# Transformer trunk: gated delta-rule mixing, feed-forward layers and forgetting attention

A Trainium2 kernel in Tile, and a series of changes to it. Each change is traced through the code, then its result is given.

The kernel keeps activations as eight feature blocks of 128 partitions by 512 tokens and streams weights through `land` (DMA into `wf`) and `halve` (a high and a low F32R part). Projections accumulate on the tensor engine in single-bank PSUM tiles (`prj` 3, `mid` 2, `sm` 2, `ob` 1), and the scalar and vector engines empty those banks. The Python code first runs as generator tasks that record instructions in a `Plan`; each `yield` names what to wait for, such as signals, ready times or banks. `ordered` then lists the recorded groups by planned start, and they are issued in that order. Tile adds the semaphores and gives each tile its slot at its first write, so slot counts per tag and the planned order on each engine decide whether the kernel can be built.

## The inputs

The reference program's inputs, by name, type and shape:

~~~text
x: float32 [1, 512, 1024]
pre_mix_norm: float32 [2, 1024]
post_mix_norm: float32 [2, 1024]
pre_ffn_norm: float32 [2, 1024]
post_ffn_norm: float32 [2, 1024]
w_ffn_in: float32 [2, 1024, 5632]
w_ffn_out: float32 [2, 2816, 1024]
gdn_w_in: float32 [1, 1024, 4112]
gdn_conv: float32 [1, 4, 3072]
gdn_a_log: float32 [1, 8]
gdn_dt_bias: float32 [1, 8]
gdn_out_norm: float32 [1, 128]
gdn_w_out: float32 [1, 1024, 1024]
kv_norm: float32 [1024]
w_kv: float32 [1024, 2064]
b_forget: float32 [16]
fox_w_q: float32 [1, 1024, 1024]
fox_w_o: float32 [1, 1024, 1024]
~~~

## The kernel

This version passes the check below. Parts that the changes do not touch are left out, as marked.

~~~python
from contextlib import ExitStack
import numpy as np
import concourse.bass as bass
import concourse.tile as tile
from concourse import mybir
from concourse._compat import with_exitstack
from concourse.tensor_handle import DRamTensorHandle, PSumTensorHandle, SBTensorHandle
F32 = mybir.dt.float32
F32R = mybir.dt.float32r
BF16 = mybir.dt.bfloat16
AF = mybir.ActivationFunctionType
ALU = mybir.AluOpType
AX = mybir.AxisListType
P = 128
T = 512
D = 1024
KT = D // P
NC = T // P
GH = 8
FH = 16
DFF = 2816
FT = DFF // P
EPS = 1e-6
NEG = -1e30
ORDERED = {mybir.EngineType.PE, mybir.EngineType.DVE, mybir.EngineType.Activation, mybir.EngineType.Pool,
           mybir.EngineType.SP}
SLACK = 0.1
NEVER = 1e9
class Tile:
    def __init__(self, tag, index, pool, shape, dt, name, kw):
        self.tag, self.index, self.name, self.tile = tag, index, name, None
        self.before, self.last, self.cells, self.uses, self.first = None, None, {}, [], None
        space = str(pool.space)
        handle = PSumTensorHandle if bass.MemoryType.PSUM in space else DRamTensorHandle if bass.MemoryType.DRAM in space else SBTensorHandle
        self.proto = handle(name, shape, dt).ap()
        self.make = lambda: pool.tile(shape, dt, name=name, **kw)
    def real(self):
        if self.tile is None:
            self.tile = self.make()
        return self.tile
class View:
    def __init__(self, tensor, steps, proto):
        self.tensor, self.steps, self.proto = tensor, steps, proto
    def __getattr__(self, name):
        if name in ("rearrange", "bitcast", "unsqueeze", "broadcast_to"):
            return lambda *a, **k: View(self.tensor, (*self.steps, (name, a, k)), getattr(self.proto, name)(*a, **k))
        return getattr(self.proto, name)
    def __getitem__(self, key):
        return View(self.tensor, (*self.steps, ("__getitem__", (key,), {})), self.proto[key])
    def real(self):
        v = self.tensor.real()
        for name, a, k in self.steps:
            v = getattr(v, name)(*a, **k)
        return v
    def cells(self):
        (row, n), *dims = self.proto.ap
        key = (self.proto.offset, self.proto.ap, self.proto.dtype)
        if key not in CELLS:
            b = 2 if self.proto.dtype == BF16 else 4
            at = np.zeros(1, int) + self.proto.offset % row
            for step, count in dims:
                at = (at[:, None] + step * np.arange(count)[None]).reshape(-1)
            cols = np.unique(at * b // 128)
            p0 = self.proto.offset // row
            CELLS[key] = [(q, int(c)) for q in range(p0 // 32, (p0 + n - 1) // 32 + 1) for c in cols]
        return CELLS[key]
CELLS = {}
class Item:
    def __init__(self, eng, call, op, args, kw, plan):
        self.eng, self.call, self.op, self.args, self.kw = eng, call, op, args, kw
        self.on = "SP" if op == "dma_start" else eng
        self.busy, self.late, self.shares, self.outs, self.ins, self.grid = plan.noted
        self.step = plan.step
    def issue(self):
        real = lambda v: v.real() if isinstance(v, View) else v
        self.call(*[real(v) for v in self.args], **{k: real(v) for k, v in self.kw.items()})
class Group:
    def __init__(self, index, item):
        self.index, self.on, self.items, self.busy = index, item.on, [item], item.busy
        self.late, self.shares, self.grid = item.late, item.shares, item.grid
        self.before, self.after = {}, {}
def change(old, new):
    if None in (old, new) or old == new:
        return 0.0
    return 0.09 if new[0] and not old[0] else 0.05 if old[1:] != new[1:] else 0.0
class Plan:
    def __init__(self):
        self.free = dict.fromkeys(("PE", "DVE", "ACT", "POOL", "SP"), 0.0)
        self.written, self.read = {}, {}
        self.base, self.tags, self.bufs, self.held = {}, {}, {}, set()
        self.shared, self.finish, self.grid = [], 0.0, None
        self.items, self.step = [], 0
    def now(self):
        return self.free["PE"]
    def idle_until(self, t):
        self.free["PE"] = max(self.free["PE"], t)
    def engine(self, eng, name):
        plan = self
        class Planned:
            def __getattr__(self, op):
                def emit(*args, **kw):
                    plan.note(name, op, args, kw)
                    plan.items.append(Item(name, getattr(eng, op), op, args, kw, plan))
                return emit
        return Planned()
    def tile(self, tag, bufs, pool, shape, dt, name):
        names = self.tags.setdefault(tag or name, [])
        self.bufs[tag or name] = bufs
        assert len(names) < bufs or names[-bufs].name not in self.held, (tag, names[-bufs].name)
        at = 0.0
        t = Tile(tag or name, len(names), pool, shape, dt, name, dict(tag=tag, bufs=bufs) if tag else {})
        if len(names) >= bufs:
            old = names[-bufs].name
# ... lines 114 to 121 left out
    def parts(ap):
        row, *dims = ap.ap
        lo = ap.offset % row[0] if row[0] else ap.offset
        hi = lo + sum(max(0, step) * (n - 1) for step, n in dims)
        return range(lo // P, hi // P + 1)
    def hold(self, t, on=True):
        (self.held.add if on else self.held.discard)(t.tensor.name)
    def drop(self, t):
        self.read[t.tensor.name] = {0: 0.0}
    def slot(self, tag):
# ... lines 132 to 135 left out
        old = names[-bufs].name
        if not self.read.get(old) or old in self.held:
            return NEVER
        return max(v for d in (self.written, self.read) for v in d.get(old, {}).values())
    def ready(self, *aps):
        t = 0.0
        for ap in aps:
            name = ap.tensor.name
            d = self.written.get(name, {})
            t = max([t, self.base.get(name, 0.0)] + [d.get(i, 0.0) for i in self.parts(ap)])
        return t
    def cost(self, eng, op, out, ins, kw):
        n = 1
        for d in out.shape[1:]:
            n *= d
        psum = any(bass.MemoryType.PSUM in str(a.space) for a in ins)
        if eng == "SP" or op == "dma_start":
            return n * 4 * out.shape[0] / 380e3, 2.0 if eng == "SP" else 5.0
        if eng == "PE":
            w = ins[0]
            rows, cols = w.shape[0], out.shape[0]
            if w.dtype == F32R:
                t = max(0.109, n / 2400 + 0.0135)
            elif w.dtype == BF16:
                t = n / 2400 + 0.01
            elif op == "transpose":
                t = 0.109
            elif rows <= 32:
                t = 0.026
            elif rows <= 64:
                t = 0.117
            elif cols == 64:
                t = 0.112 * n / P
            else:
                t = 2 * max(0.111, n / 1200)
            self.grid = (w.dtype == F32R, rows <= 32, rows <= 64, cols <= 64)
            return t, 0.2
        if eng == "ACT":
            m = 1
            for d in ins[0].shape[1:]:
                m *= d
            t = (m + (172 if psum else 224)) / 1200
            if not isinstance(kw.get("scale", 1.0), float):
                t += 0.09
            if kw.get("accum_out") is not None:
                t += 0.19
            return t, 0.06
# ... lines 183 to 197 left out
    def note(self, eng, op, args, kw):
# ... lines 199 to 238 left out
        self.noted = (busy, late, shares, outs, ins, self.grid if op in ("matmul", "transpose") else None)
def groups_of(items):
    groups = []
    tables = [None, [], []]
# ... lines 243 to 252 left out
        def after(other, lat):
            if other is not g:
                follow[other] = max(follow.get(other, -1.0), lat)
# ... lines 256 to 293 left out
    return groups
def listed(groups, key, backward=False):
    fore, aft = ("after", "before") if backward else ("before", "after")
    need = {g: len(getattr(g, fore)) for g in groups}
    est = dict.fromkeys(groups, 0.0)
    engines = ("PE", "DVE", "ACT", "POOL", "SP")
    avail = {e: [] for e in engines}
    for g in groups:
        if not need[g]:
            avail[g.on].append(g)
    free = dict.fromkeys(engines, 0.0)
    start, shared, grid = {}, [], None
    while True:
        best = None
        for e in engines:
            if avail[e]:
                at = max(free[e], min(est[g] for g in avail[e]))
                if best is None or at < best[0]:
                    best = (at, e)
        if best is None:
            break
        at, e = best
        can = [g for g in avail[e] if est[g] <= at + 1e-9]
        g = min(can, key=lambda g: (key[g], g.index))
        if e == "PE" and g.grid != grid:
            same = [o for o in can if o.grid == grid and key[o] < key[g] + STAY]
            if same:
                g = min(same, key=lambda g: (key[g], g.index))
        avail[e].remove(g)
        if g.shares:
            for a, b in shared:
                if a < at + g.busy and b > at:
                    at = b
        start[g] = at
        end = at + g.busy
        if g.grid is not None:
            end += change(g.grid, grid) if backward else change(grid, g.grid)
            grid = g.grid
        free[e] = end
        if g.shares:
            shared = sorted([x for x in shared if x[1] > best[0] - 1] + [(at, end)])
        for o, lat in getattr(g, aft).items():
            need[o] -= 1
            est[o] = max(est[o], at if lat < -1 else end + lat)
            if not need[o]:
                avail[o.on].append(o)
    assert len(start) == len(groups)
    return start
def ordered(items):
    groups = groups_of(items)
    key = {g: g.index for g in groups}
    best = None
    for _ in range(ROUNDS):
        start = listed(groups, key)
        span = max(start[g] + g.busy for g in groups)
        if best is None or span < best[0]:
            best = (span, start)
        LOG.append(span)
        back = listed(groups, {g: -(start[g] + g.busy) for g in groups}, True)
        key = {g: -(back[g] + g.busy) for g in groups}
    start = best[1]
    return sorted(groups, key=lambda g: (start[g], g.index)), start
ROUNDS = 4
STAY = 0.0
LOG = []
@with_exitstack
def trunk(
    ctx: ExitStack,
    tc: tile.TileContext,
    xT: bass.AP,
# ... lines 364 to 366 left out
    heads: bass.AP,
    w_small: bass.AP,
    w_gdn: bass.AP,
    w_gdn_out: bass.AP,
# ... lines 371 to 379 left out
):
    nc = tc.nc
    plan = Plan()
    PE, DVE, ACT, POOL, SP = (
# ... lines 384 to 386 left out
    def pool(name, bufs=1, **kw):
        return ctx.enter_context(tc.tile_pool(name=name, bufs=bufs, **kw))
# ... lines 389 to 398 left out
    def nm(s):
        counter[0] += 1
        return f"{s}_{counter[0]}"
    def t2(tag, bufs, dt=F32, p=None):
        return plan.tile(tag, bufs, (p or kpool), [P, T], dt, nm(tag))
    def a_tile():
        return t2("a", 8, p=apool)
    def w_tile():
        return t2("w", 8)
    def h_pair(dt=F32R):
        return plan.tile("h", 8, hpool, [P, 2, T], dt, nm("h"))
    def b_pair(dt=F32R):
        return plan.tile("b", 23, bpool, [P, 2, T], dt, nm("b"))
    def small(shape, tag, bufs, dt=F32):
        return plan.tile(tag, bufs, spool, shape, dt, nm(tag))
    def bank(tag, bufs):
        return plan.tile(tag, bufs, psum, [P, T], F32, nm(tag))
    def prj():
        return bank("prj", 3)
    def mid():
        return bank("mid", 2)
    def sm():
        return bank("sm", 2)
    def obank():
        return bank("ob", 1)
    def f(ap):
        return ap.bitcast(F32)
    def ck(c, n=P):
        return slice(c * n, (c + 1) * n)
    cst_sb = plan.tile(None, 1, const, [P, 2, P], F32, "cst_sb")
# ... lines 429 to 431 left out
    gains_sb = plan.tile(None, 1, const, [P, gains.shape[1]], F32, "gains_sb")
    heads_sb = plan.tile(None, 1, const, [P, 32], F32, "heads_sb")
    conv_sb = plan.tile(None, 1, const, [P, 24, 4], F32, "conv_sb")
    def gain(i, kt):
        return gains_sb[:, i * KT + kt : i * KT + kt + 1]
    PRE_MIX, POST_MIX, PRE_FFN, POST_FFN, KVN = 0, 2, 4, 6, 8
    onorm = gains_sb[:, 9 * KT : 9 * KT + 1]
    identb = plan.tile(None, 1, const, [P, P], BF16, "identb")
    negb = plan.tile(None, 1, const, [P, P], BF16, "negb")
    negq = plan.tile(None, 1, const, [P, P], BF16, "negq")
    SLR = plan.tile(None, 1, const, [P, P], F32R, "SLR")
    ones = plan.tile(None, 1, const, [P, P], F32, "ones")
    mhalf = plan.tile(None, 1, const, [P, NC], F32, "mhalf")
    phalf = plan.tile(None, 1, const, [P, NC], F32, "phalf")
    junk0 = plan.tile(None, 1, const, [P, 1], F32, "junk0")
# ... lines 447 to 449 left out
    def signal(name, after=0.0):
        signals[name] = max(plan.now(), current[0][5], plan.finish)
    def spawn(gen, prio=0.0):
        tasks.append([prio, len(tasks), plan.now(), gen, (), 0.0])
# ... lines 454 to 499 left out
    def land(pieces=1):
        i = len(landed)
        src, n, _, cols, _, _ = seq[i]
        t = plan.tile("wf", 4, wpool, [P, KT, P], F32, nm("wf"))
        landed.append(t)
        step = n // pieces
        return [lambda k=k: SP.dma_start(out=t[:, k : k + step, :cols], in_=src[:, k : k + step])
                for k in range(0, n, step)]
    def halve(pieces=1, act=ACT, dve=None):
        i = len(ready)
        _, n, eng, cols, thin, ahead = seq[i]
        t = landed[i]
        if ahead:
            hi, lo = (b_pair().rearrange("p a (b c) -> p (a b) c", c=P) for _ in range(2))
        else:
            hi = plan.tile("wh", 4, wpool, [P, KT, P], F32R, nm("wh"))
            ring.append(i)
        if ahead:
            ready.append((hi, lo))
        elif not thin:
            lo = plan.tile("wl", 4, wpool, [P, KT, P], F32R, nm("wl"))
            ready.append((hi[:, :, :cols], lo[:, :, :cols]))
        else:
            lo = hi[:, :, cols:]
            ready.append(hi[:, :, : 2 * cols])
        landed[i] = None
        left[i] = n * T
        index[hi.tensor.name] = i
        step = n // pieces
        def piece(k):
            a, h, l = (w[:, k : k + step, :cols] for w in (t, hi, lo))
            act.activation(h, a, AF.Copy)
            (dve or eng).tensor_tensor(out=l, in0=a, in1=f(h), op=ALU.subtract)
        return [lambda k=k: piece(k) for k in range(0, n, step)]
    left = {}
    ring = []
    def landing():
        while len(landed) < min(used[0] + 5 + AHEAD, len(ready) + 4, len(seq)):
            for go in land():
                go()
# ... lines 540 to 558 left out
    def calm(x=0.3):
        return lambda: plan.free["DVE"] - x
    def unit():
        i = used[0]
        used[0] += 1
        while len(ready) <= i:
            next_halves()
        landing()
        return ready[i]
    def spent(hi, n):
        i = index[hi.tensor.name]
        left[i] -= n
        if not left[i]:
            signals[f"left{i}"] = plan.now()
    MM = 0.216
    def product(ps, w, k, xp, first, last, tok=slice(0, T)):
        hi, lo = w
        PE.matmul(ps, lhsT=hi[:, k], rhs=xp[:, 0, tok], start=first, stop=False)
        PE.matmul(ps, lhsT=lo[:, k], rhs=xp[:, 0, tok], start=False, stop=False)
        PE.matmul(ps, lhsT=hi[:, k], rhs=xp[:, 1, tok], start=False, stop=last)
        spent(hi, tok.stop - tok.start)
    def thin_product(ps, w, k, xp):
        for i in range(2):
            PE.matmul(ps[0:32], lhsT=w[:, k], rhs=xp[:, i], start=k == 0 and i == 0, stop=k == KT - 1 and i == 1)
        spent(w, T)
    def products(ps, w, h, n=KT, first=True, last=True, tok=slice(0, T)):
        for k in range(n):
            yield (max(plan.base[ps.tensor.name], plan.ready(w[0][:, k], w[1][:, k], h[k][:, 0, tok], h[k][:, 1, tok])),)
            product(ps, w, k, h[k], first and k == 0, last and k == n - 1, tok)
    def split(pair, src):
        ACT.activation(pair[:, 0], src, AF.Copy)
        DVE.tensor_tensor(out=pair[:, 1], in0=src, in1=f(pair[:, 0]), op=ALU.subtract)
    HALF = (slice(0, T // 2), slice(T // 2, T))
    def accumulate(acc, src, k, tok, act=ACT, dve=DVE):
        sq = w_tile() if k else acc
        act.activation(sq[:, tok], src, AF.Square)
        if k:
            dve.tensor_tensor(out=acc[:, tok], in0=acc[:, tok], in1=sq[:, tok], op=ALU.add)
    def token_sums(ps, src, chunks):
        for c in chunks:
            PE.matmul(ps[:, c : c + 1], lhsT=src[:, ck(c)], rhs=ones[:, 0:1], start=True, stop=True)
    def token_rsqrt(acc, tok, r, use):
        cs = range(tok.start // P, tok.stop // P)
        sl = slice(cs[0], cs[-1] + 1)
        yield ("#sm", plan.ready(acc[:, tok]))
        ps = sm()
        token_sums(ps, acc, cs)
        m = small([P, NC], "tokr", 4)
        DVE.tensor_scalar(out=m[:, sl], in0=ps[:, sl], scalar1=1.0 / D, scalar2=EPS, op0=ALU.mult, op1=ALU.add)
        POOL.tensor_tensor(out=r[:, sl], in0=m[:, sl], in1=mhalf[:, sl], op=ALU.pow)
        yield ("done", "#mid")
        ps = mid()
        for c in cs:
            PE.transpose(ps[:, ck(c)], r[:, c : c + 1].broadcast_to([P, P]), ident)
        use(ps[:, tok])
    def halves_of(x, k, sets, hs, tok, act=ACT, dve=DVE):
        for (g, _), h in zip(sets, hs):
            hi, lo, src = h[k][:, 0, tok], h[k][:, 1, tok], x[k][:, tok]
            act.activation(hi, src, AF.Copy, scale=gain(g, k))
            dve.scalar_tensor_tensor(out=lo, in0=src, scalar=gain(g, k), in1=f(hi), op0=ALU.mult, op1=ALU.subtract)
    class Norm:
        def __init__(self, name, sets):
            self.name, self.sets = name, sets
            self.h = [[alloc() for _ in range(KT)] for _, alloc in sets]
            self.acc, self.rs, self.r = w_tile(), w_tile(), small([P, NC], "tokn", 2)
        def factor(self, i, tok):
            def use(ps):
                ACT.activation(self.rs[:, tok], ps, AF.Copy)
            yield from token_rsqrt(self.acc, tok, self.r, use)
            signal(f"{self.name}.rs{i}")
    def boundary(i, x, mix, acc, g, norm):
        tok = HALF[i]
        r = small([P, NC], "tokp", 2)
        banks = []
        yield from token_rsqrt(acc, tok, r, banks.append)
        plan.hold(banks[0])
        for k in range(KT + 1):
# ... lines 636 to 659 left out
    def mix_tiles():
        pairs = [b_pair(F32) for _ in range(KT // 2)]
        return [pairs[o // 2][:, o % 2] for o in range(KT)]
    def parts(n):
        return [range(k, min(k + KT, n)) for k in range(0, n, KT)]
    def out_products(ops, g, wait, x, norm_of, mix=None):
# ... lines 666 to 692 left out
        for o in range(early, KT - TAIL):
            yield ("#ob",) if wait and o == early else ("#prj",)
            ps = obank() if wait and o == early else prj()
            for r in parts(nk):
                yield from products(ps, unit(), ops[r[0] :], len(r), r[0] == 0, r[-1] == nk - 1)
# ... lines 698 to 709 left out
    TAIL = 3
    AHEAD = 3
    def add(w, eng, n=KT, cols=P, thin=False, ahead=False):
        seq.append((w, n, eng, cols, thin, ahead))
    def out_units(w, k0, nk, eng, tail=True):
        def one(o, e=None):
            for r in parts(nk):
                add(w[o][:, k0 + r[0] : k0 + r[-1] + 1], e or eng(), len(r))
        for o in range(KT - TAIL if tail else KT):
            one(o)
        if tail:
            for o in range(KT - TAIL, KT):
                one(o, DVE)
    def first_units(norm):
        ws = []
        yield ("#ob",)
        pss = [obank()]
        for _ in range(2):
            yield ("#prj",)
            pss.append(prj())
        for i, tok in enumerate(HALF):
            for group in ((0, 1), (2,)):
                for k in range(KT):
                    yield (f"{norm.name}.h{i}.{k}",)
                    for j in group:
                        if len(ws) <= j:
                            ws.append(unit())
                        product(pss[j][:, tok], ws[j], k, norm.h[0][k], k == 0, k == KT - 1, tok)
        return set_aside(pss)
    def set_aside(pss):
        raw = [b_pair(F32) for _ in range((len(pss) + 1) // 2)]
        raw = [raw[i // 2][:, i % 2] for i in range(len(pss))]
        for t, ps in zip(raw, pss):
            ACT.activation(t, ps, AF.Copy)
        return raw
    def softplus_parts(dst, src, tmp, act=ACT, dve=DVE):
        relu, e, z, z2 = (tmp() for _ in range(4))
        dve.tensor_scalar(out=relu, in0=src, scalar1=0.0, scalar2=None, op0=ALU.max)
        dve.scalar_tensor_tensor(out=e, in0=relu, scalar=-2.0, in1=src, op0=ALU.mult, op1=ALU.add)
        act.activation(e, e, AF.Exp)
        dve.tensor_scalar(out=z, in0=e, scalar1=2.0, scalar2=None, op0=ALU.add)
# ... lines 751 to 757 left out
        dve.scalar_tensor_tensor(out=dst, in0=e, scalar=2.0, in1=relu, op0=ALU.mult, op1=ALU.add)
    def token_logits(ps, norm, dst, n=2):
        rows = w_tile()
        m = n * 16
        DVE.tensor_tensor(out=rows[0:m], in0=ps[0:m], in1=norm.rs[0:m], op=ALU.mult)
        yield ("done", "#sm")
        ps = sm()
        for c in range(NC):
            PE.transpose(ps[:, ck(c, m)], rows[0:m, ck(c)], ident[0:m, 0:m])
        part = ps[:, 0 : NC * m].rearrange("p (c i h) -> p c i h", i=n, h=16)
        DVE.tensor_copy(dst, part[:, :, 0])
        if n == 2:
            DVE.tensor_tensor(out=dst, in0=part[:, :, 1], in1=dst, op=ALU.add)
    def sc(name, dt=F32):
        return plan.tile(None, 1, const, [P, NC, GH], dt, name)
    beta, g, eG, eGn, egl, w_t, u_t, q_t = (sc(n) for n in ("beta", "g", "eG", "eGn", "egl", "w_t", "u_t", "q_t"))
    ghl = plan.tile(None, 1, const, [P, 2, NC, GH], F32R, "ghl")
    EG, KA, og = [], [], [None] * GH
    diag = []
    def blocks():
        return b_pair(F32).rearrange("p a (b c) -> p (a b) c", c=32)
    def gates(ps, n0):
        yield ("n0.rs0",)
        ba = small([P, NC, 16], "ba", 1)
        yield from token_logits(ps, n0, ba, 1)
        ealog = small([P, GH], "ealog", 1)
        ACT.activation(ealog, heads_sb[:, 0:8], AF.Exp)
        ta = small([P, NC, GH], "sp", 5)
        DVE.tensor_tensor(
            out=ta, in0=ba[:, :, 8:16], in1=heads_sb[:, 8:16].unsqueeze(1).broadcast_to([P, NC, GH]), op=ALU.add
        )
        softplus_parts(g, ta, lambda: small([P, NC, GH], "sp", 5), ACT, DVE)
        DVE.scalar_tensor_tensor(
            out=g, in0=g, scalar=-1.0, in1=ealog.unsqueeze(1).broadcast_to([P, NC, GH]), op0=ALU.mult, op1=ALU.mult
        )
        DVE.tensor_copy(ghl[:, 0], g)
        DVE.tensor_tensor(out=ghl[:, 1], in0=g, in1=f(ghl[:, 0]), op=ALU.subtract)
        ACT.activation(beta, ba[:, :, 0:8], AF.Exp, scale=-1.0)
        DVE.tensor_scalar(out=beta, in0=beta, scalar1=1.0, scalar2=None, op0=ALU.add)
        DVE.reciprocal(out=beta, in_=beta)
        signal("g")
        yield ("done", "#sm")
        gflat = g.rearrange("p c h -> p (c h)")
        ps = sm()
        PE.matmul(ps[:, 0:32], lhsT=U, rhs=gflat, start=True, stop=True)
        PE.matmul(ps[:, 32:64], lhsT=ones, rhs=gflat, start=True, stop=True)
        ACT.activation(eG.rearrange("p c h -> p (c h)"), ps[:, 0:32], AF.Exp)
        DVE.tensor_scalar(out=eGn, in0=eG, scalar1=-1.0, scalar2=None, op0=ALU.mult)
        ACT.activation(egl.rearrange("p c h -> p (c h)"), ps[:, 32:64], AF.Exp)
        Ub = U.unsqueeze(1).unsqueeze(1).broadcast_to([P, 2, NC, P])
        def steps(hd):
            u2 = b_pair()
            DVE.tensor_tensor(
                out=u2.rearrange("p i (c t) -> p i c t", t=P), in0=Ub,
                in1=f(ghl)[:, :, :, hd : hd + 1].broadcast_to([P, 2, NC, P]), op=ALU.mult,
            )
            return u2
        u2 = [steps(0), steps(1)]
        for hd in range(GH):
            if hd % 2 == 0:
                EG.append(b_pair(F32))
            yield ("#mid", plan.ready(u2[hd]))
            ps = mid()
            PE.matmul(ps, lhsT=SLR, rhs=u2[hd][:, 0], start=True, stop=False)
            PE.matmul(ps, lhsT=SLR, rhs=u2[hd][:, 1], start=False, stop=False)
            PE.matmul(ps, lhsT=identb, rhs=negb.unsqueeze(1).broadcast_to([P, NC, P]), start=False, stop=True)
            ACT.activation(EG[hd // 2][:, hd % 2], ps, AF.Exp)
            if hd + 2 < GH:
                u2.append(steps(hd + 2))
        signal("E")
    def conv_taps(ps, rs, i, dst):
        raw = ps
        if rs is not None:
# ... lines 831 to 842 left out
    def k_post(hd, ps, rs):
        kT = KA[hd // 2][0][:, hd % 2]
        AT = KA[hd // 2][1][:, hd % 2]
# ... lines 846 to 902 left out
    def into_place(q, TTd):
        AT2 = KA[q][1].rearrange("p h (c t) -> p (h c) t", t=P)
        for b in range(4):
            rows = slice(b * 32, b * 32 + 32)
            DVE.tensor_copy(AT2[rows, :, b * 32 : b * 32 + 32], TTd[rows, q * 8 : q * 8 + 8])
    def merge(q, Td):
# ... lines 909 to 919 left out
        X = w_tile().rearrange("p (g s) -> p g s", s=64)
        ps = mid().rearrange("p (g s) -> p g s", s=64)
        for g8 in range(8):
            for p0 in (0, 64):
                PE.matmul(ps[p0 + 32 : p0 + 64, g8, 0:32], lhsT=AT2[p0 : p0 + 32, g8, p0 + 32 : p0 + 64],
                          rhs=tn[p0 : p0 + 32, g8, 0:32], start=True, stop=True)
        for p0 in (0, 64):
            DVE.tensor_copy(X[p0 + 32 : p0 + 64, :, 0:32], ps[p0 + 32 : p0 + 64, :, 0:32])
        yield ("done", "#mid")
        ps = mid().rearrange("p (g s) -> p g s", s=64)
        for g8 in range(8):
            for p0 in (0, 64):
                PE.matmul(ps[p0 : p0 + 32, g8, 0:32], lhsT=X[p0 + 32 : p0 + 64, g8, 0:32],
                          rhs=AT2[p0 + 32 : p0 + 64, g8, p0 + 32 : p0 + 64], start=True, stop=True)
            PE.matmul(ps[32:64, g8, 0:32], lhsT=AT2[32:64, g8, 32:64], rhs=X[32:64, g8, 0:32], start=True, stop=True)
        for p0 in (0, 64):
            ACT.activation(AT2[p0 : p0 + 32, :, p0 + 32 : p0 + 64], ps[p0 : p0 + 32, :, 0:32], AF.Copy, scale=-1.0)
        ACT.activation(tn[32:64, :, 0:32], ps[32:64, :, 0:32], AF.Copy, scale=-1.0)
        yield ("done", "#mid")
        ps = mid().rearrange("p (g s) -> p g s", s=64)
        for g8 in range(8):
            PE.matmul(ps[64:128, g8], lhsT=AT2[0:64, g8, 64:128], rhs=tn[0:64, g8], start=True, stop=True)
        X = w_tile().rearrange("p (g s) -> p g s", s=64)
        DVE.tensor_copy(X[64:128], ps[64:128])
        yield ("done", "#mid")
        ps = mid().rearrange("p (g s) -> p g s", s=64)
        for g8 in range(8):
            PE.matmul(ps[0:64, g8], lhsT=X[64:128, g8], rhs=AT2[64:128, g8, 64:128], start=True, stop=True)
        ACT.activation(AT2[0:64, :, 64:128], ps[0:64], AF.Copy, scale=-1.0)
        signal(f"T{q}")
    Q, V, Z = {}, {}, []
    def q_post(hd, ps, rs):
        kT, E = KA[hd // 2][0][:, hd % 2], EG[hd // 2][:, hd % 2]
        pq = b_pair(F32)
        qT, PT = pq[:, 0], pq[:, 1]
        Q[hd] = (qT, PT)
        yield (calm(),)
        yield from conv_taps(ps, rs, hd, qT)
        ACT.activation(qT, qT, AF.Silu)
        yield ("#a",)
        sq = a_tile()
        ACT.activation(sq, qT, AF.Square)
        yield (plan.ready(qT), "#mid")
        ps = mid()
        for c in range(NC):
            PE.matmul(ps[:, ck(c)], lhsT=kT[:, ck(c)], rhs=qT[:, ck(c)], start=True, stop=True)
        DVE.tensor_tensor(out=PT, in0=ps, in1=E, op=ALU.mult)
        yield (plan.ready(sq), "#sm")
        ps = sm()
        token_sums(ps, sq, range(NC))
        DVE.tensor_scalar(
            out=q_t[:, :, hd], in0=ps[:, 0:NC], scalar1=EPS * P, scalar2=EPS * EPS * P, op0=ALU.mult, op1=ALU.add
        )
        signal(f"q{hd}")
    def v_post(hd, ps, rs):
        yield (calm(), "#a")
        vT = a_tile()
# ... lines 977 to 983 left out
        for c in range(NC):
            ACT.activation(vu[:, ck(c)], ps[:, ck(c)], AF.Copy, scale=u_t[:, c, hd : hd + 1])
        V[hd] = vu
        signal(f"v{hd}", 2.0)
    def z_post(hd, ps, rs):
        if hd % 2 == 0:
            Z.append(b_pair(F32))
        zs = Z[hd // 2][:, hd % 2]
        if rs is not None:
            DVE.tensor_tensor(out=zs, in0=ps, in1=rs, op=ALU.mult)
            plan.hold(ps, False)
        yield ("E",)
        ACT.activation(zs, ps if rs is None else zs, AF.Silu)
        plan.hold(ps, False)
        signal(f"z{hd}", 2.0)
    def recurrence(hd):
        kT, AT, E = KA[hd // 2][0][:, hd % 2], KA[hd // 2][1][:, hd % 2], EG[hd // 2][:, hd % 2]
        yield (f"T{hd // 2}", f"q{hd}", f"v{hd}") + ((f"s{hd - 1}",) if hd else ()) + ("#mid",)
        qT, PT = Q[hd]
        vu = V[hd]
        ps = mid()
        for c in range(NC - 1):
            PE.transpose(ps[:, ck(c)], kT[:, ck(c)], ident)
        kd = w_tile()
        for c in range(NC - 1):
            DVE.tensor_scalar(
                out=kd[:, ck(c)], in0=ps[:, ck(c)], scalar1=E[:, c * P + P - 1 : c * P + P], scalar2=None, op0=ALU.mult
            )
        ms = small([P, NC], "ms", 2)
        junk = small([P, P], "junk", 1)
        o = w_tile()
        S = None
        for c in range(NC):
            rhs = vu[:, ck(c)]
            if S is not None:
                yield (plan.ready(S), "#sm", "#ob")
                ps = sm()
                PE.matmul(ps[:, :P], lhsT=kT[:, ck(c)], rhs=S, start=True, stop=True)
                rhs = small([P, P], "rhs", 2)
                DVE.scalar_tensor_tensor(
                    out=rhs, in0=ps[:, :P], scalar=eGn[:, c, hd : hd + 1], in1=vu[:, ck(c)], op0=ALU.mult, op1=ALU.add
                )
                ps = obank()
                PE.matmul(ps[:, :P], lhsT=qT[:, ck(c)], rhs=S, start=True, stop=True)
                ACT.activation(o[:, ck(c)], ps[:, :P], AF.Copy, scale=eG[:, c, hd : hd + 1])
            yield (plan.ready(rhs), "#sm")
            ps = sm()
            PE.matmul(ps[:, :P], lhsT=AT[:, ck(c)], rhs=rhs, start=True, stop=True)
            y = small([P, P], "y", 2)
            ACT.activation(y, ps[:, :P], AF.Copy, scale=w_t[:, c, hd : hd + 1])
            yield (plan.ready(y), "#sm", "#ob")
            if c < NC - 1:
                ps = sm()
                PE.matmul(ps[:, :P], lhsT=kd[:, ck(c)], rhs=y, start=True, stop=True)
                S2 = small([P, P], "S", 3)
                if S is None:
                    DVE.tensor_copy(S2, ps[:, :P])
                else:
                    DVE.scalar_tensor_tensor(
                        out=S2, in0=S, scalar=egl[:, c, hd : hd + 1], in1=ps[:, :P], op0=ALU.mult, op1=ALU.add
                    )
            ps = obank()
            PE.matmul(ps[:, :P], lhsT=PT[:, ck(c)], rhs=y, start=True, stop=True)
            if S is None:
                DVE.tensor_copy(o[:, ck(c)], ps[:, :P])
            else:
                DVE.tensor_tensor(out=o[:, ck(c)], in0=ps[:, :P], in1=o[:, ck(c)], op=ALU.add)
            ACT.activation(junk, o[:, ck(c)], AF.Square, accum_out=ms[:, c : c + 1])
            S = S2
        signal(f"s{hd}")
# ... lines 1054 to 1072 left out
    def ffn_main(x, layer, norm, norm_of=None):
# ... lines 1074 to 1093 left out
        for j in range(len(raw), 2 * (F1 if norm_of else FT)):
            yield ("#prj",)
            ps = prj()
            yield from products(ps, unit(), h)
            if j < len(raw) + 2 and signals.get(wait, 1e9) > plan.now():
                todo.append((j, *set_aside([ps])))
                continue
# ... lines 1101 to 1129 left out
    def last_products(ops, x):
# ... lines 1131 to 1135 left out
        spawn(turned(x, xt), -1)
        def sums(c, ps):
            t = small([P, 1], "ss", 4)
            ACT.activation(w_tile(), ps, AF.Square, accum_out=t)
            return t
# ... lines 1141 to 1179 left out
    spf = plan.tile(None, 1, const, [P, NC, FH], F32, "spf")
# ... lines 1181 to 1183 left out
    def forget(ps, norm):
# ... lines 1185 to 1205 left out
        crow[0] = plan.tile(None, 1, dram, [FH, 2, T], F32, "crow")
        SP.dma_start(out=crow[0], in_=f(rows[0:FH]))
        signal("crow")
    HEAD = (slice(0, 64), slice(64, 128))
# ... lines 1210 to 1220 left out
    QZ, KL = [], []
    def fk_post(pr, ps, rs):
        kf = w_tile()
        DVE.tensor_tensor(out=kf, in0=ps, in1=rs, op=ALU.mult)
# ... lines 1225 to 1234 left out
        signal(f"fk{pr}", 4.0)
    def fq_post(pr, ps, rs):
        qf = w_tile()
        DVE.scalar_tensor_tensor(out=qf, in0=ps, scalar=0.125, in1=rs, op0=ALU.mult, op1=ALU.mult)
# ... lines 1239 to 1290 left out
    def values(pr, i, pp, o_ps):
# ... lines 1292 to 1309 left out
        for b in range(i + 1):
            for j in range(2):
                PE.matmul(o_ps[0][64 * j : 64 * j + 64, ck(i)], lhsT=vt[b][:, v0 + 64 * j : v0 + 64 * j + 64],
                          rhs=pT[:, j, ck(b)], start=b == 0, stop=b == i)
        signal(f"av{pr}.{i}")
        if i == 0:
            op = b_pair()
            split(op, o_ps[0])
            oT[pr] = op
            signal(f"av{pr}", 1.2)
            signal(f"oT{pr}", 2.0)
    phase = [0]
    def eng():
        phase[0] += 1
        return POOL if phase[0] % 3 == 0 else DVE
    def eng_mix():
        phase[0] += 1
        return DVE if phase[0] % 3 == 0 else POOL
    GDN_ORDER = [("k", i) for i in range(5)] + [("z", 0), ("k", 5), ("z", 1), ("k", 6), ("z", 2), ("k", 7)]
    GDN_ORDER += [("z", i) for i in range(3, GH)]
    for hd in range(GH):
        GDN_ORDER += [("q", hd), ("v", hd)]
    for kind, hd in GDN_ORDER:
        add(w_gdn["qkvz".index(kind) * GH + hd], DVE)
        if (kind, hd) == ("k", 0):
            add(w_small[0], DVE, cols=16)
    out_units(w_gdn_out, 0, KT, eng)
    def ffn_units(layer):
        if layer:
            for j in range(2 * FT):
                add(w_ffn_in[layer, j], DVE, ahead=j < AHEAD)
            for u in range(FT):
                add(w_down[u], DVE)
            return
        for i in range(2):
            for j in range(2 * F1 * i, 2 * (FT if i else F1)):
                add(w_ffn_in[layer, j], DVE if j < 4 else eng(), ahead=j < AHEAD)
            out_units(w_ffn_out[layer], F1 * i, FT - F1 if i else F1, eng, i == 1)
    ffn_units(0)
    for pr in range(FH // 2):
        add(w_q[pr], DVE if pr < 6 else eng_mix(), ahead=pr < AHEAD)
    add(w_small[1], DVE, cols=16, thin=True)
    for half in range(2):
        for pr in range(4 * half, 4 * half + 4):
# ... lines 1354 to 1359 left out
    def main():
        ACT.dma_start(out=gains_sb, in_=gains)
        x0 = [a_tile() for _ in range(KT)]
        for t in x0:
            plan.hold(t)
        loads = [lambda k=k: SP.dma_start(out=x0[k], in_=xT[:, k]) for k in range(KT)]
        first, logits, second = land(2), land(), land()
        for go in (loads[0], first[0], loads[1], first[1], loads[2], *logits, *loads[3:], *second):
            go()
        ACT.dma_start(out=cst_sb, in_=cst[:, 0:2])
        ACT.dma_start(out=cst_w[:, 0 : 3 * P].rearrange("p (a b) -> p a b", b=P), in_=cst[:, 2:5])
        ACT.dma_start(out=heads_sb, in_=heads)
        ACT.dma_start(out=conv_sb, in_=conv)
        DVE.memset(ones, 1.0)
        DVE.memset(mhalf, -0.5)
        DVE.memset(phalf, 0.5)
        ACT.activation(junk0, phalf[:, 0:1], AF.Exp)
        warm = mid()
        for _ in range(11):
            PE.matmul(warm[:, 0:P], lhsT=ones, rhs=ones, start=True, stop=True)
        plan.drop(warm)
        n0 = Norm("n0", [(PRE_MIX, b_pair)])
        hs = [h_pair() for _ in range(KT)]
        full = slice(0, T)
        first, logits = halve(2, ACT, DVE), halve(1, ACT, DVE)
        for k in range(KT + 2):
            if k < KT:
                halves_of(x0, k, n0.sets, n0.h, full, ACT, DVE)
            if k < 2:
                first[k]()
            else:
                accumulate(n0.acc, x0[k - 2], k - 2, full, ACT, DVE)
            if k == 2:
                logits[0]()
        DVE.tensor_copy(identb, ident)
        DVE.tensor_copy(negb, negm)
        DVE.tensor_copy(negq, future)
        DVE.tensor_copy(SLR, SL)
        def first_factor():
            yield from n0.factor(0, full)
        spawn(halver(), 5)
        def scaled_halves():
            yield ("n0.rs0",)
            t = []
            for k in range(KT + 1):
# ... lines 1405 to 1414 left out
        def operand():
            return (hs, None) if signals.get("n0.s", NEVER) <= plan.now() + 1.0 else (n0.h[0], n0.rs)
        spawn(first_factor(), -4)
        spawn(scaled_halves(), -2.8)
        diag.append(blocks())
        h = n0.h[0]
        spawn(inverse(), -2.5)
        for kind, hd in GDN_ORDER:
            if kind == "k" and hd % 2 == 0:
                KA.append((b_pair(F32), b_pair(F32)))
            if kind in "qv" and hd >= 3:
                yield (f"s{hd - 3}",)
            yield ("#prj",)
            ps = prj()
            op, rs = operand()
            if (kind, hd) == ("k", 0):
                yield ("#prj",)
                ws, pb = [unit(), unit()], prj()
                for k in range(KT):
                    product(ps, ws[0], k, h[k], k == 0, k == KT - 1)
                    product(pb[:16], ws[1], k, h[k], k == 0, k == KT - 1)
                    yield (plan.ready(h[min(k + 1, KT - 1)][:, 1]),)
                spawn(gates(pb, n0), -3)
            else:
                yield from products(ps, unit(), op)
            plan.hold(ps)
            spawn(dict(q=q_post, k=k_post, v=v_post, z=z_post)[kind](hd, ps, rs), -2)
            if kind == "v":
                spawn(recurrence(hd), -3)
        x = []
        def reload():
            for k in range(KT):
                t = a_tile()
                ACT.dma_start(out=t, in_=xT[:, k])
                x.append(t)
        yield tuple(f"og{i}" for i in range(GH - 1))
        def get_x():
            if not x:
                reload()
            return x
# ... lines 1455 to 1499 left out
def layout(x, pre_mix_norm, post_mix_norm, pre_ffn_norm, post_ffn_norm, w_ffn_in, w_ffn_out, gdn_w_in, gdn_conv,
           gdn_a_log, gdn_dt_bias, gdn_out_norm, gdn_w_out, kv_norm, w_kv, b_forget, fox_w_q, fox_w_o):
    c = np.ascontiguousarray
    def cols(w):
        k, m = w.shape
        return c(w.reshape(k // P, P, m // P, P).transpose(2, 1, 0, 3))
    def parts(v):
        return v.reshape(-1, P).T
    def rep(v):
        return np.broadcast_to(v[None], (P, v.shape[0]))
# ... lines 1510 to 1536 left out
def program(arrays):
    import concourse.bacc as bacc
    nc = bacc.Bacc("TRN2", target_bir_lowering=False, num_devices=1, dynamic_dma_scratch_size=2048)
    args = [
        nc.dram_tensor(f"in_{n}_dram", a.shape, mybir.dt.from_np(a.dtype), kind="ExternalInput").ap()
        for n, a in arrays.items()
    ]
    args.append(nc.dram_tensor("out_0_dram", (P, NC, D), F32, kind="ExternalOutput").ap())
# ... lines 1545 to 1555 left out
~~~

## The check

Each version is built for the chip and then run in the instruction-level simulator with its race detector on. The run must end, and the outputs must be finite and agree with the reference within bounds. A version can fail by a data race (a PSUM bank conflict among them), a semaphore race, a deadlock, NaN or inf, wrong values, a read of memory that it has not written, or a refusal by the build. The simulator fills memory that was never written with NaN and refuses most reads of bytes that still belong to an earlier tile. Tile gives a tile its slot at its first write; tiles of one tag take their slots in the order in which the code first writes them, while other ready work may be reordered; a deadlock over slots is found when the kernel is built.

## Change 1, to the kernel above

~~~diff
--- before.py
+++ after.py
@@ -166,6 +166,8 @@
                 t = 0.117
             elif cols == 64:
                 t = 0.112 * n / P
+            elif cols == 32:
+                t = 0.03
             else:
                 t = 2 * max(0.111, n / 1200)
             self.grid = (w.dtype == F32R, rows <= 32, rows <= 64, cols <= 64)
@@ -596,7 +598,9 @@
             dve.tensor_tensor(out=acc[:, tok], in0=acc[:, tok], in1=sq[:, tok], op=ALU.add)
     def token_sums(ps, src, chunks):
         for c in chunks:
-            PE.matmul(ps[:, c : c + 1], lhsT=src[:, ck(c)], rhs=ones[:, 0:1], start=True, stop=True)
+            for b in range(4):
+                PE.matmul(ps[ck(b, 32), c : c + 1], lhsT=src[:, c * P + b * 32 : c * P + b * 32 + 32],
+                          rhs=ones[:, 0:1], start=True, stop=True)
     def token_rsqrt(acc, tok, r, use):
         cs = range(tok.start // P, tok.stop // P)
         sl = slice(cs[0], cs[-1] + 1)
@@ -779,7 +783,7 @@
     def gates(ps, n0):
         yield ("n0.rs0",)
         ba = small([P, NC, 16], "ba", 1)
-        yield from token_logits(ps, n0, ba, 1)
+        yield from token_logits(ps, n0, ba)
         ealog = small([P, GH], "ealog", 1)
         ACT.activation(ealog, heads_sb[:, 0:8], AF.Exp)
         ta = small([P, NC, GH], "sp", 5)
~~~

The change splits each `token_sums` matmul into four that write 32 partitions each, adds a planner cost for 32-column weights, and has `gates` call `token_logits` with its default `n=2`. Two things are to be checked: whether the four `start=True` matmuls together leave every partition of column `c` with its own complete sum, and whether all 32 rows of `pb` that `token_logits` reads have been written.

Each of the four `token_sums` matmuls takes 32 columns of `src` as `lhsT`, contracts all 128 partitions against `ones[:, 0:1]`, and writes `ps[ck(b, 32), c : c + 1]`. The Trainium skill's PSUM page says that a starting matmul clears status bits, not data, in its bank and only in the 32-partition quadrants that it writes. Every sum is one matmul, so column `c` is complete in all 128 partitions.

`gates` receives `pb`, a fresh `prj` bank. Its weights are added with `cols=16` and no `thin`, so `halve` hands out 16 columns, and the main loop writes `product(pb[:16], ws[1], ...)`. The low weight part is already summed into those same 16 rows. With the default `n=2`, `token_logits` sets `m = 32`, and its first instruction multiplies `ps[0:m]` by `norm.rs[0:m]`.

Rows 16 to 31 of `pb` are written by nothing, so this vector read takes 16 unwritten rows. On a chip they would hold stale data, which the closing add would put into `ba`.

Verdict: it reads memory that it has not written, or goes out of bounds.

Result: the version read memory that it had not written, or went out of bounds.

~~~text
RuntimeError: Attempt to read data for psum tensor prj_57_173 (id: 3) accessed memory that's partially uninitialized
~~~

## Change 2, to the kernel above

~~~diff
--- before.py
+++ after.py
@@ -166,6 +166,8 @@
                 t = 0.117
             elif cols == 64:
                 t = 0.112 * n / P
+            elif cols == 32:
+                t = 0.03
             else:
                 t = 2 * max(0.111, n / 1200)
             self.grid = (w.dtype == F32R, rows <= 32, rows <= 64, cols <= 64)
@@ -596,7 +598,9 @@
             dve.tensor_tensor(out=acc[:, tok], in0=acc[:, tok], in1=sq[:, tok], op=ALU.add)
     def token_sums(ps, src, chunks):
         for c in chunks:
-            PE.matmul(ps[:, c : c + 1], lhsT=src[:, ck(c)], rhs=ones[:, 0:1], start=True, stop=True)
+            for b in range(4):
+                PE.matmul(ps[ck(b, 32), c : c + 1], lhsT=src[:, c * P + b * 32 : c * P + b * 32 + 32],
+                          rhs=ones[:, 0:1], start=True, stop=True)
     def token_rsqrt(acc, tok, r, use):
         cs = range(tok.start // P, tok.stop // P)
         sl = slice(cs[0], cs[-1] + 1)
@@ -779,7 +783,7 @@
     def gates(ps, n0):
         yield ("n0.rs0",)
         ba = small([P, NC, 16], "ba", 1)
-        yield from token_logits(ps, n0, ba, 1)
+        yield from token_logits(ps, n0, ba)
         ealog = small([P, GH], "ealog", 1)
         ACT.activation(ealog, heads_sb[:, 0:8], AF.Exp)
         ta = small([P, NC, GH], "sp", 5)
@@ -998,7 +1002,7 @@
         signal(f"z{hd}", 2.0)
     def recurrence(hd):
         kT, AT, E = KA[hd // 2][0][:, hd % 2], KA[hd // 2][1][:, hd % 2], EG[hd // 2][:, hd % 2]
-        yield (f"T{hd // 2}", f"q{hd}", f"v{hd}") + ((f"s{hd - 1}",) if hd else ()) + ("#mid",)
+        yield (f"T{hd // 2}", f"q{hd}", f"v{hd}") + ((f"s{hd - 2}",) if hd > 1 else ()) + ("#mid",)
         qT, PT = Q[hd]
         vu = V[hd]
         ps = mid()
@@ -1009,7 +1013,7 @@
             DVE.tensor_scalar(
                 out=kd[:, ck(c)], in0=ps[:, ck(c)], scalar1=E[:, c * P + P - 1 : c * P + P], scalar2=None, op0=ALU.mult
             )
-        ms = small([P, NC], "ms", 2)
+        ms = small([P, NC], "ms", 3)
         junk = small([P, P], "junk", 1)
         o = w_tile()
         S = None
@@ -1019,7 +1023,7 @@
                 yield (plan.ready(S), "#sm", "#ob")
                 ps = sm()
                 PE.matmul(ps[:, :P], lhsT=kT[:, ck(c)], rhs=S, start=True, stop=True)
-                rhs = small([P, P], "rhs", 2)
+                rhs = small([P, P], "rhs", 3)
                 DVE.scalar_tensor_tensor(
                     out=rhs, in0=ps[:, :P], scalar=eGn[:, c, hd : hd + 1], in1=vu[:, ck(c)], op0=ALU.mult, op1=ALU.add
                 )
@@ -1029,13 +1033,13 @@
             yield (plan.ready(rhs), "#sm")
             ps = sm()
             PE.matmul(ps[:, :P], lhsT=AT[:, ck(c)], rhs=rhs, start=True, stop=True)
-            y = small([P, P], "y", 2)
+            y = small([P, P], "y", 3)
             ACT.activation(y, ps[:, :P], AF.Copy, scale=w_t[:, c, hd : hd + 1])
             yield (plan.ready(y), "#sm", "#ob")
             if c < NC - 1:
                 ps = sm()
                 PE.matmul(ps[:, :P], lhsT=kd[:, ck(c)], rhs=y, start=True, stop=True)
-                S2 = small([P, P], "S", 3)
+                S2 = small([P, P], "S", 5)
                 if S is None:
                     DVE.tensor_copy(S2, ps[:, :P])
                 else:
@@ -1332,7 +1336,7 @@
     for kind, hd in GDN_ORDER:
         add(w_gdn["qkvz".index(kind) * GH + hd], DVE)
         if (kind, hd) == ("k", 0):
-            add(w_small[0], DVE, cols=16)
+            add(w_small[0], DVE, cols=16, thin=True)
     out_units(w_gdn_out, 0, KT, eng)
     def ffn_units(layer):
         if layer:
@@ -1432,7 +1436,7 @@
                 ws, pb = [unit(), unit()], prj()
                 for k in range(KT):
                     product(ps, ws[0], k, h[k], k == 0, k == KT - 1)
-                    product(pb[:16], ws[1], k, h[k], k == 0, k == KT - 1)
+                    thin_product(pb, ws[1], k, h[k])
                     yield (plan.ready(h[min(k + 1, KT - 1)][:, 1]),)
                 spawn(gates(pb, n0), -3)
             else:
~~~

The change splits `token_sums` by quadrant, makes the first logits product thin, lets `recurrence(hd)` wait for `s{hd - 2}`, and gives `ms`, `rhs`, `y` and `S` more slots. Two things are to be checked: whether `thin_product` fills the 32 rows of `pb` that `token_logits` reads, and whether the slots of every recurrence tag, `junk` included, suffice for two heads in progress together.

With `thin=True`, `halve` puts the high part in columns 0–15 of `hi` and the low part in 16–31 through `lo = hi[:, :, cols:]`. `thin_product` uses these 32 columns as `lhsT` and writes `ps[0:32]` in 16 matmuls, so the 32 rows that `token_logits` reads are written.

The wait on `s{hd - 2}` lets heads A and B, the next one, run together. `ms`, `rhs`, `y` and `S` now have 3, 3, 3 and 5 slots, but `junk = small([P, P], "junk", 1)` has one. Each head makes one `junk` tile and writes it with the Square of all four chunks, so A keeps the slot until its fourth Square.

The tasks alternate at their yields, and B's chunk-0 Square comes on ACT before A's last. It waits for A's slot. A's last Square stands behind it, on a queue the Trainium skill's PSUM page calls strict FIFO. So do the `eG` copies that empty the single `ob` bank and the `halve` copies that free the four `wf` slots. Nothing can move: deadlock.

Verdict: it deadlocks.

Result: the version deadlocked.

~~~text
DeadlockException: Deadlock detected!
Tile wf_409_2007 (needed by I-2008, InstDMACopy from kernel.py::76) is waiting for a slot of tag 'wf' of pool 'weights' (bufs=4); all of that tag's slots are held by wf_259_1633, wf_273_1841, wf_368_1853, wf_393_1923.
Tile junk_309_1958 (needed by I-1960, InstActivation from kernel.py::76) is waiting for a slot of tag 'junk' of pool 'small' (bufs=1); all of that tag's slots are held by junk_302_1930.
Tile ob_334_1988 (needed by I-1989, InstMatmult from kernel.py::76) is waiting for a slot of tag 'ob' of pool 'psum' (bufs=1); all of that tag's slots are held by ob_329_1974.
If the tiles on a line above must be live at the same time, raise bufs= for their tag or give some of them another tag.
  line 1555, in kernel: nc = program(arrays)
  line 1549, in program: with tile.TileContext(nc) as tc:
~~~

## Change 3, to the kernel above

~~~diff
--- before.py
+++ after.py
@@ -166,6 +166,8 @@
                 t = 0.117
             elif cols == 64:
                 t = 0.112 * n / P
+            elif cols == 32:
+                t = 0.03
             else:
                 t = 2 * max(0.111, n / 1200)
             self.grid = (w.dtype == F32R, rows <= 32, rows <= 64, cols <= 64)
@@ -596,7 +598,9 @@
             dve.tensor_tensor(out=acc[:, tok], in0=acc[:, tok], in1=sq[:, tok], op=ALU.add)
     def token_sums(ps, src, chunks):
         for c in chunks:
-            PE.matmul(ps[:, c : c + 1], lhsT=src[:, ck(c)], rhs=ones[:, 0:1], start=True, stop=True)
+            for b in range(4):
+                PE.matmul(ps[ck(b, 32), c : c + 1], lhsT=src[:, c * P + b * 32 : c * P + b * 32 + 32],
+                          rhs=ones[:, 0:1], start=True, stop=True)
     def token_rsqrt(acc, tok, r, use):
         cs = range(tok.start // P, tok.stop // P)
         sl = slice(cs[0], cs[-1] + 1)
@@ -779,7 +783,7 @@
     def gates(ps, n0):
         yield ("n0.rs0",)
         ba = small([P, NC, 16], "ba", 1)
-        yield from token_logits(ps, n0, ba, 1)
+        yield from token_logits(ps, n0, ba)
         ealog = small([P, GH], "ealog", 1)
         ACT.activation(ealog, heads_sb[:, 0:8], AF.Exp)
         ta = small([P, NC, GH], "sp", 5)
@@ -998,7 +1002,7 @@
         signal(f"z{hd}", 2.0)
     def recurrence(hd):
         kT, AT, E = KA[hd // 2][0][:, hd % 2], KA[hd // 2][1][:, hd % 2], EG[hd // 2][:, hd % 2]
-        yield (f"T{hd // 2}", f"q{hd}", f"v{hd}") + ((f"s{hd - 1}",) if hd else ()) + ("#mid",)
+        yield (f"T{hd // 2}", f"q{hd}", f"v{hd}") + ((f"s{hd - 2}",) if hd > 1 else ()) + ("#mid",)
         qT, PT = Q[hd]
         vu = V[hd]
         ps = mid()
@@ -1009,8 +1013,8 @@
             DVE.tensor_scalar(
                 out=kd[:, ck(c)], in0=ps[:, ck(c)], scalar1=E[:, c * P + P - 1 : c * P + P], scalar2=None, op0=ALU.mult
             )
-        ms = small([P, NC], "ms", 2)
-        junk = small([P, P], "junk", 1)
+        ms = small([P, NC], "ms", 3)
+        junk = small([P, P], "junk", 2)
         o = w_tile()
         S = None
         for c in range(NC):
@@ -1029,13 +1033,13 @@
             yield (plan.ready(rhs), "#sm")
             ps = sm()
             PE.matmul(ps[:, :P], lhsT=AT[:, ck(c)], rhs=rhs, start=True, stop=True)
-            y = small([P, P], "y", 2)
+            y = small([P, P], "y", 3)
             ACT.activation(y, ps[:, :P], AF.Copy, scale=w_t[:, c, hd : hd + 1])
             yield (plan.ready(y), "#sm", "#ob")
             if c < NC - 1:
                 ps = sm()
                 PE.matmul(ps[:, :P], lhsT=kd[:, ck(c)], rhs=y, start=True, stop=True)
-                S2 = small([P, P], "S", 3)
+                S2 = small([P, P], "S", 5)
                 if S is None:
                     DVE.tensor_copy(S2, ps[:, :P])
                 else:
@@ -1332,7 +1336,7 @@
     for kind, hd in GDN_ORDER:
         add(w_gdn["qkvz".index(kind) * GH + hd], DVE)
         if (kind, hd) == ("k", 0):
-            add(w_small[0], DVE, cols=16)
+            add(w_small[0], DVE, cols=16, thin=True)
     out_units(w_gdn_out, 0, KT, eng)
     def ffn_units(layer):
         if layer:
@@ -1432,7 +1436,7 @@
                 ws, pb = [unit(), unit()], prj()
                 for k in range(KT):
                     product(ps, ws[0], k, h[k], k == 0, k == KT - 1)
-                    product(pb[:16], ws[1], k, h[k], k == 0, k == KT - 1)
+                    thin_product(pb, ws[1], k, h[k])
                     yield (plan.ready(h[min(k + 1, KT - 1)][:, 1]),)
                 spawn(gates(pb, n0), -3)
             else:
~~~

The change splits `token_sums` by quadrant, makes the first logits product thin, lets two heads of `recurrence` overlap, and adds slots to `ms`, `junk`, `y` and `S`. Two things are to be checked: whether the two slots of `rhs` suffice when two heads alternate, and whether `thin_product` and `token_logits` agree on which rows of `pb` hold the high and low weight parts.

A head makes an `rhs` tile in chunks 1 to 3; chunk 0 uses `vu`. DVE writes it and the `AT` matmul is its only reader. The head's next `rhs` needs a new `S`, which needs `y`, which needs that matmul, so a head never has two unread `rhs` tiles. The wait on `s{hd - 2}` admits two heads, hence two tiles for two slots. `junk` is held by each head across its four Squares: two heads, two slots. An update of `S` needs the old and new state, four tiles of five; `ms` and `y` have three slots for two heads.

`halve` with `thin` puts the high part in columns 0–15 and the low part in 16–31. `thin_product` multiplies these 32 columns by both halves of each operand block, 16 matmuls into `ps[0:32]`, started only at `k == 0 and i == 0`. `token_logits` with `m = 32` transposes those rows; in `"p (c i h)"`, `i` is 0 for high and 1 for low, and the add joins them into the full logit.

Verdict: it passes the check.

Result: the version passed the check.

## Change 4, to the kernel above

~~~diff
--- before.py
+++ after.py
@@ -594,15 +594,20 @@
         act.activation(sq[:, tok], src, AF.Square)
         if k:
             dve.tensor_tensor(out=acc[:, tok], in0=acc[:, tok], in1=sq[:, tok], op=ALU.add)
-    def token_sums(ps, src, chunks):
+    def token_sums(ps, src, chunks, first=True, last=True):
         for c in chunks:
-            PE.matmul(ps[:, c : c + 1], lhsT=src[:, ck(c)], rhs=ones[:, 0:1], start=True, stop=True)
-    def token_rsqrt(acc, tok, r, use):
+            for b in range(4):
+                PE.matmul(ps[ck(b, 32), c : c + 1], lhsT=src[:, c * P + b * 32 : c * P + b * 32 + 32],
+                          rhs=ones[:, 0:1], start=first and (last or c == 0), stop=last and (first or c == NC - 1))
+    def token_rsqrt(acc, tok, r, use, ps=None):
         cs = range(tok.start // P, tok.stop // P)
         sl = slice(cs[0], cs[-1] + 1)
-        yield ("#sm", plan.ready(acc[:, tok]))
-        ps = sm()
-        token_sums(ps, acc, cs)
+        if ps is None:
+            yield ("#sm", plan.ready(acc[:, tok]))
+            ps = sm()
+            token_sums(ps, acc, cs)
+        else:
+            yield (plan.ready(ps[:, sl]),)
         m = small([P, NC], "tokr", 4)
         DVE.tensor_scalar(out=m[:, sl], in0=ps[:, sl], scalar1=1.0 / D, scalar2=EPS, op0=ALU.mult, op1=ALU.add)
         POOL.tensor_tensor(out=r[:, sl], in0=m[:, sl], in1=mhalf[:, sl], op=ALU.pow)
@@ -617,10 +622,11 @@
             act.activation(hi, src, AF.Copy, scale=gain(g, k))
             dve.scalar_tensor_tensor(out=lo, in0=src, scalar=gain(g, k), in1=f(hi), op0=ALU.mult, op1=ALU.subtract)
     class Norm:
-        def __init__(self, name, sets):
+        def __init__(self, name, sets, sums=None):
             self.name, self.sets = name, sets
             self.h = [[alloc() for _ in range(KT)] for _, alloc in sets]
-            self.acc, self.rs, self.r = w_tile(), w_tile(), small([P, NC], "tokn", 2)
+            self.sums = sums
+            self.acc, self.rs, self.r = None if sums is not None else w_tile(), w_tile(), small([P, NC], "tokn", 2)
         def factor(self, i, tok):
             def use(ps):
                 ACT.activation(self.rs[:, tok], ps, AF.Copy)
~~~

The change splits `token_sums` into four 32-partition matmuls with `first` and `last` flags, and gives `token_rsqrt` and `Norm` optional arguments for sums already formed. Two things are to be checked: whether under the default flags each quadrant's matmul starts and completes its own sum in column `c`, and whether every caller left as it was still gets an allocated `acc` and a written `ps`.

With `first` and `last` at their default True, `first and (last or c == 0)` and `last and (first or c == NC - 1)` are True for every chunk. Each matmul contracts all 128 partitions in one pass and writes 32 sums to partitions 32b to 32b+31, from columns `c * P + b * 32` onward. The Trainium skill's PSUM page limits the clearing by a starting matmul to status bits of its bank in the quadrants it writes, so data in other columns stays. Four matmuls finish all 128 partitions of column `c`, in token order.

The calls `token_rsqrt(self.acc, tok, self.r, use)` and `token_rsqrt(acc, tok, r, banks.append)` pass four arguments. `ps` is then None, a bank comes from `sm()`, and `token_sums` fills the columns `cs`, exactly the range `sl` that DVE reads. `Norm("n0", [(PRE_MIX, b_pair)])` leaves `sums` None; the conditional is only the first of three tuple values, so `acc` is a `w_tile()`. `gates` still takes `n=1` and reads the 16 rows of `pb[:16]`.

Verdict: it passes the check.

Result: the version passed the check.

## Change 5, on top of change 3

This one passes the check and is taken as given; later changes start from it.

~~~diff
--- before.py
+++ after.py
@@ -150,7 +150,8 @@
             n *= d
         psum = any(bass.MemoryType.PSUM in str(a.space) for a in ins)
         if eng == "SP" or op == "dma_start":
-            return n * 4 * out.shape[0] / 380e3, 2.0 if eng == "SP" else 5.0
+            size = n * 4 * out.shape[0]
+            return size / 380e3, 3.0 if eng == "SP" else 3.3 + size / 60e3
         if eng == "PE":
             w = ins[0]
             rows, cols = w.shape[0], out.shape[0]
@@ -163,11 +164,11 @@
             elif rows <= 32:
                 t = 0.026
             elif rows <= 64:
-                t = 0.117
+                t = 0.06
             elif cols == 64:
                 t = 0.112 * n / P
             elif cols == 32:
-                t = 0.03
+                t = 0.021
             else:
                 t = 2 * max(0.111, n / 1200)
             self.grid = (w.dtype == F32R, rows <= 32, rows <= 64, cols <= 64)
@@ -728,11 +729,11 @@
         ws = []
         yield ("#ob",)
         pss = [obank()]
-        for _ in range(2):
+        for _ in range(3):
             yield ("#prj",)
             pss.append(prj())
         for i, tok in enumerate(HALF):
-            for group in ((0, 1), (2,)):
+            for group in ((0, 1), (2, 3)):
                 for k in range(KT):
                     yield (f"{norm.name}.h{i}.{k}",)
                     for j in group:
@@ -941,15 +942,21 @@
         ACT.activation(tn[32:64, :, 0:32], ps[32:64, :, 0:32], AF.Copy, scale=-1.0)
         yield ("done", "#mid")
         ps = mid().rearrange("p (g s) -> p g s", s=64)
-        for g8 in range(8):
-            PE.matmul(ps[64:128, g8], lhsT=AT2[0:64, g8, 64:128], rhs=tn[0:64, g8], start=True, stop=True)
+        for g in range(4):
+            for o in (0, 64):
+                PE.matmul(ps[o : o + 64, g], lhsT=AT2[0:64, g + o // 16, 64:128], rhs=tn[0:64, g + o // 16],
+                          start=True, stop=True)
         X = w_tile().rearrange("p (g s) -> p g s", s=64)
-        DVE.tensor_copy(X[64:128], ps[64:128])
+        DVE.tensor_copy(X[64:128, 0:4], ps[0:64, 0:4])
+        DVE.tensor_copy(X[64:128, 4:8], ps[64:128, 0:4])
         yield ("done", "#mid")
         ps = mid().rearrange("p (g s) -> p g s", s=64)
-        for g8 in range(8):
-            PE.matmul(ps[0:64, g8], lhsT=X[64:128, g8], rhs=AT2[64:128, g8, 64:128], start=True, stop=True)
-        ACT.activation(AT2[0:64, :, 64:128], ps[0:64], AF.Copy, scale=-1.0)
+        for g in range(4):
+            for o in (0, 64):
+                PE.matmul(ps[o : o + 64, g], lhsT=X[64:128, g + o // 16], rhs=AT2[64:128, g + o // 16, 64:128],
+                          start=True, stop=True)
+        ACT.activation(AT2[0:64, 0:4, 64:128], ps[0:64, 0:4], AF.Copy, scale=-1.0)
+        ACT.activation(AT2[0:64, 4:8, 64:128], ps[64:128, 0:4], AF.Copy, scale=-1.0)
         signal(f"T{q}")
     Q, V, Z = {}, {}, []
     def q_post(hd, ps, rs):
@@ -1023,7 +1030,7 @@
                 yield (plan.ready(S), "#sm", "#ob")
                 ps = sm()
                 PE.matmul(ps[:, :P], lhsT=kT[:, ck(c)], rhs=S, start=True, stop=True)
-                rhs = small([P, P], "rhs", 2)
+                rhs = small([P, P], "rhs", 3)
                 DVE.scalar_tensor_tensor(
                     out=rhs, in0=ps[:, :P], scalar=eGn[:, c, hd : hd + 1], in1=vu[:, ck(c)], op0=ALU.mult, op1=ALU.add
                 )
@@ -1329,10 +1336,10 @@
     def eng_mix():
         phase[0] += 1
         return DVE if phase[0] % 3 == 0 else POOL
-    GDN_ORDER = [("k", i) for i in range(5)] + [("z", 0), ("k", 5), ("z", 1), ("k", 6), ("z", 2), ("k", 7)]
-    GDN_ORDER += [("z", i) for i in range(3, GH)]
-    for hd in range(GH):
-        GDN_ORDER += [("q", hd), ("v", hd)]
+    GDN_ORDER = [(s[0], int(s[1])) for s in (
+        "k0 k1 k2 z0 z1 k3 k4 k5 k6 q0 z2 k7 z3 z4 z5 z6 "
+        "z7 v0 q1 v1 q2 v2 q3 v3 q4 v4 q5 v5 q6 v6 q7 v7"
+    ).split()]
     for kind, hd in GDN_ORDER:
         add(w_gdn["qkvz".index(kind) * GH + hd], DVE)
         if (kind, hd) == ("k", 0):
@@ -1367,8 +1374,8 @@
         for t in x0:
             plan.hold(t)
         loads = [lambda k=k: SP.dma_start(out=x0[k], in_=xT[:, k]) for k in range(KT)]
-        first, logits, second = land(2), land(), land()
-        for go in (loads[0], first[0], loads[1], first[1], loads[2], *logits, *loads[3:], *second):
+        first, logits, second = land(4), land(), land()
+        for go in (first[0], loads[0], first[1], loads[1], first[2], loads[2], first[3], *logits, *loads[3:], *second):
             go()
         ACT.dma_start(out=cst_sb, in_=cst[:, 0:2])
         ACT.dma_start(out=cst_w[:, 0 : 3 * P].rearrange("p (a b) -> p a b", b=P), in_=cst[:, 2:5])
@@ -1385,13 +1392,13 @@
         n0 = Norm("n0", [(PRE_MIX, b_pair)])
         hs = [h_pair() for _ in range(KT)]
         full = slice(0, T)
-        first, logits = halve(2, ACT, DVE), halve(1, ACT, DVE)
+        first, logits = halve(4, ACT, DVE), halve(1, ACT, DVE)
         for k in range(KT + 2):
             if k < KT:
                 halves_of(x0, k, n0.sets, n0.h, full, ACT, DVE)
-            if k < 2:
+            if k < 4:
                 first[k]()
-            else:
+            if k > 1:
                 accumulate(n0.acc, x0[k - 2], k - 2, full, ACT, DVE)
             if k == 2:
                 logits[0]()
~~~

## Change 6, on top of change 5

~~~diff
--- before.py
+++ after.py
@@ -942,21 +942,15 @@
         ACT.activation(tn[32:64, :, 0:32], ps[32:64, :, 0:32], AF.Copy, scale=-1.0)
         yield ("done", "#mid")
         ps = mid().rearrange("p (g s) -> p g s", s=64)
-        for g in range(4):
-            for o in (0, 64):
-                PE.matmul(ps[o : o + 64, g], lhsT=AT2[0:64, g + o // 16, 64:128], rhs=tn[0:64, g + o // 16],
-                          start=True, stop=True)
+        for g8 in range(8):
+            PE.matmul(ps[64:128, g8], lhsT=AT2[0:64, g8, 64:128], rhs=tn[0:64, g8], start=True, stop=True)
         X = w_tile().rearrange("p (g s) -> p g s", s=64)
-        DVE.tensor_copy(X[64:128, 0:4], ps[0:64, 0:4])
-        DVE.tensor_copy(X[64:128, 4:8], ps[64:128, 0:4])
+        DVE.tensor_copy(X[64:128], ps[64:128])
         yield ("done", "#mid")
         ps = mid().rearrange("p (g s) -> p g s", s=64)
-        for g in range(4):
-            for o in (0, 64):
-                PE.matmul(ps[o : o + 64, g], lhsT=X[64:128, g + o // 16], rhs=AT2[64:128, g + o // 16, 64:128],
-                          start=True, stop=True)
-        ACT.activation(AT2[0:64, 0:4, 64:128], ps[0:64, 0:4], AF.Copy, scale=-1.0)
-        ACT.activation(AT2[0:64, 4:8, 64:128], ps[64:128, 0:4], AF.Copy, scale=-1.0)
+        for g8 in range(8):
+            PE.matmul(ps[0:64, g8], lhsT=X[64:128, g8], rhs=AT2[64:128, g8, 64:128], start=True, stop=True)
+        ACT.activation(AT2[0:64, :, 64:128], ps[0:64], AF.Copy, scale=-1.0)
         signal(f"T{q}")
     Q, V, Z = {}, {}, []
     def q_post(hd, ps, rs):
@@ -1009,7 +1003,7 @@
         signal(f"z{hd}", 2.0)
     def recurrence(hd):
         kT, AT, E = KA[hd // 2][0][:, hd % 2], KA[hd // 2][1][:, hd % 2], EG[hd // 2][:, hd % 2]
-        yield (f"T{hd // 2}", f"q{hd}", f"v{hd}") + ((f"s{hd - 2}",) if hd > 1 else ()) + ("#mid",)
+        yield (f"T{hd // 2}", f"q{hd}", f"v{hd}") + ((f"s{hd - 1}",) if hd else ()) + ("#mid",)
         qT, PT = Q[hd]
         vu = V[hd]
         ps = mid()
~~~

The change returns the last two product stages of `merge` to eight single-half matmuls each, and makes `recurrence(hd)` wait for `s{hd - 1}` instead of `s{hd - 2}`. Two things are to be checked: whether each stage of `merge` reads only partitions of `ps` and `X` that were written, and whether the longer wait, with the main loop's `s{hd - 3}` wait, lets every head obtain its tiles and finish.

The first restored stage writes `ps[64:128, g8]` for all eight `g8`, 8 × 64 = 512 columns, one bank. `DVE.tensor_copy(X[64:128], ps[64:128])` reads exactly those rows. The second stage takes `lhsT=X[64:128, g8]`, all written by that copy, and writes `ps[0:64, g8]` of a new `mid()` bank; the ACT copy reads only `ps[0:64]`. The other half of `X` and of each bank is never read.

`recurrence(hd)` needs `T{hd // 2}`, `q{hd}`, `v{hd}` and `s{hd - 1}`. In `GDN_ORDER` all `k` products precede `v0`, so no `k` product stands behind a wait on `s`. The products `q` and `v` of head `hd` wait for an `s` signal only from head 3 on, namely `s{hd - 3}`. Each of these waits on an `s` signal points to a lower head, and head 0 waits for none, so the chain has no circle.

One head at a time in the chunk loop writes one of two `junk` slots and one of three `ms` slots. It has one unread `rhs` of three and an old and a new `S` of five, so its tiles find slots and each head reaches its `signal`. The first kernel has the same wait with fewer slots: `junk` 1, `ms` 2, `rhs` 2, `y` 2 and `S` 3.

Verdict: it passes the check.

Result: the version passed the check.
